# A change to a kernel

A Trainium2 kernel in raw Bass. Each change is traced through the code before it is run; then its result is given, and at the end why.

## The inputs

From the reference program:

~~~python
D_MODEL = 1024
BATCH = 1
SEQ = 1024
DEPTH = 1
DEC_BATCH = 8
DEC_SEQ = 1
PAST_LEN = 4096
PAGE_SIZE = 128
MLA_HEADS = 8
MLA_NOPE = 64
MLA_ROPE = 32
MLA_VDIM = 64
MLA_Q_RANK = 256
MLA_KV_RANK = 128
MLA_SCALE = (MLA_NOPE + MLA_ROPE) ** -0.5
ROPE_THETA = 10000.0
Q_BLOCK = 128
GLA_HEADS = 4
GLA_DK = 64
GLA_DV = 128
GLA_GATE_RANK = 16
GLA_TAU = 16.0
GLA_CHUNK = 64
MLA_WIDTH = MLA_HEADS * MLA_VDIM
GLA_WIDTH = GLA_HEADS * GLA_DV
MIX_WIDTH = MLA_WIDTH + GLA_WIDTH
IN_SPLITS = (MLA_Q_RANK, MLA_KV_RANK, MLA_ROPE, MLA_WIDTH, GLA_HEADS * GLA_DK, GLA_HEADS * GLA_DK, GLA_WIDTH, GLA_GATE_RANK, GLA_WIDTH)
IN_WIDTH = MLA_Q_RANK + MLA_KV_RANK + MLA_ROPE + MLA_WIDTH + 2 * GLA_HEADS * GLA_DK + GLA_WIDTH + GLA_GATE_RANK + GLA_WIDTH
DEEPNORM_ALPHA = (2 * DEPTH) ** 0.25
DEEPNORM_BETA = (8 * DEPTH) ** -0.25
NORM_EPS = 1e-6
kernel_name = "hybrid_mla_gla_deepnorm_adaln_step"
F32 = jnp.float32
~~~

The reference program's inputs, by name, type and shape:

~~~text
x_prompt: float32 [1, 1024, 1024]
x_sample: float32 [8, 1, 1024]
cache_kv_latent: float32 [1, 320, 128, 128]
cache_k_rope: float32 [1, 320, 128, 32]
state_gla: float32 [1, 8, 4, 64, 128]
page_table: int32 [8, 32]
c_prompt: float32 [1, 1024]
c_sample: float32 [8, 1024]
w_ada: float32 [1, 1024, 3072]
b_ada: float32 [1, 3072]
w_in: float32 [1, 1024, 2480]
q_norm_g: float32 [1, 256]
w_uq: float32 [1, 256, 768]
kv_norm_g: float32 [1, 128]
w_uk: float32 [1, 128, 8, 64]
w_uv: float32 [1, 128, 8, 64]
w_gate_up: float32 [1, 16, 256]
b_gate: float32 [1, 256]
gla_norm_g: float32 [1, 4, 128]
w_out: float32 [1, 1024, 1024]
ln_g: float32 [1, 1024]
ln_b: float32 [1, 1024]
~~~

## The kernel

This version passes the check below. Parts that the changes do not touch are left out, as marked.

~~~python
from contextlib import ExitStack
import numpy as np
import concourse.bass as bass
from concourse import mybir
F32 = mybir.dt.float32
F32R = mybir.dt.float32r
I32 = mybir.dt.int32
U8 = mybir.dt.uint8
ALU = mybir.AluOpType
ACT = mybir.ActivationFunctionType
AX_X = mybir.AxisListType.X
P = 128
D = 1024
SEQ = 1024
NB = 8
PAST, PAGE = 4096, 128
H, NOPE, ROPE, VD = 8, 64, 32, 64
QK = NOPE + ROPE
QR, KVR = 256, 128
GH, DK, DV, GR = 4, 64, 128, 16
W_CQ, W_CKV, W_KR, W_GM, W_GQ, W_GK, W_GV, W_GL, W_GG, W_END = (
# ... lines 22 to 24 left out
MLA_SCALE = float(QK) ** -0.5
GLA_SCALE = float(DK) ** -0.5
TAU = 16.0
T = SEQ // P
KT = D // P
CHUNKS = ((0, W_GM), (W_GM, W_GQ), (W_GQ, W_GV), (W_GG, W_END), (W_GV + 256, W_GG), (W_GV, W_GV + 256))
WIDTH = tuple(b - a for a, b in CHUNKS)
NCH = len(CHUNKS)
HALF = SEQ // 2
LEVELS = 7
WIDE = 2
ROWS = 16
SUBS = PAGE // ROWS
# ... lines 38 to 44 stand in the diff
LN_EXP_SET = 6
def shape_constants():
    r = np.arange(P)
    c = {}
    c["ident"] = np.eye(P, dtype=np.float32)
# ... lines 50 to 93 left out
def hybrid_step(nc, a, o):
    with ExitStack() as ctx:
        def sb(name, shape, dt=F32):
            return ctx.enter_context(nc.sbuf_tensor("s_" + name, shape, dt))
# ... lines 98 to 118 left out
        ident = sb("ident", [P, P])
        after = sb("after", [P, P])
# ... lines 121 to 133 left out
        F, F_parts, w_uq = in_turn(("front", [P, 2 * H * QK], F32), ("front_parts", [P, 2 * H * QK], F32R), ("w_uq", [P, 2, H * QK], F32))
# ... lines 135 to 146 left out
        banks = ctx.enter_context(nc.psum_tensor("banks", [P, 8, 512], F32))
        taken = [0]
        def carve(n, *dims, rows=P, at=None, region=None):
            region = C if region is None else region
            start = taken[0] if at is None else at
            taken[0] = start + n
            v = region[0:rows, start:start + n]
            if len(dims) > 1:
                names = "abcd"[:len(dims)]
                v = v.rearrange(f"p ({' '.join(names)}) -> p {' '.join(names)}",
                                **{k: d for k, d in zip(names, dims)})
            return v
# ... lines 159 to 168 left out
        carve(512, region=F)
# ... lines 170 to 222 left out
        S = carve(2 * DV, 2, DV)
# ... lines 224 to 226 left out
        sums_raw = carve((LEVELS + 1) * P, at=taken[0], region=act_flat)
# ... lines 228 to 230 left out
        assert taken[0] <= 4 * SEQ
        LAT, RO = ROWS * KVR, ROWS * ROPE
        def slab(t):
            return z[:, t, W_GV:W_GV + SEQ]
        q_tok = z[:, 1, W_GV:W_GV + H * QK]
        q_rt = z[:, 1, W_GV + H * QK:W_GV + H * (QK + ROPE)]
        Pm = [slab(3), slab(4), slab(0)]
# ... lines 238 to 245 stand in the diff
        qlw = carve(NB * 56, NB, 56)
        qrw = carve(NB * 32, NB, 32)
        o_new = carve(NB * (KVR + 1), NB, KVR + 1, rows=H)
        s_gmT = carve(4 * NB, 4, NB)
        nm = carve(NB * SPLITS, NB, SPLITS)
# ... lines 251 to 258 left out
        assert taken[0] <= MLA_AT + 3 * D, taken[0]
# ... lines 260 to 277 left out
        assert taken[0] <= 2 * LAT
        s_ss = sb("s_ss", [NB, 8])
        w_ukT = carve(H * P, H, P, rows=NOPE)
        assert taken[0] <= MLA_AT
        s_kz = [carve(2 * 256, 2, 256, at=2 * LAT + 512 * i, rows=NB) for i in range(2)]
        zr = z_flat
        taken[0] = 3 * W_END
# ... lines 285 to 292 stand in the diff
        p_s = [carve(P, region=zr) for _ in range(2)]
        pick = carve(2 * (P + 32), 2, P + 32, region=zr)
        assert taken[0] <= FIRST_KEYS[0] * W_END + W_GV
        taken[0] = 4 * W_END
        pTx.append(carve(4 * 4 * 40, 4, 4, 40, region=zr))
        lat.append(carve(LAT, region=zr))
        kro.append(carve(RO, region=zr))
        kroT1 = carve(4 * P, 4, P, region=zr)
        assert taken[0] <= FIRST_KEYS[1] * W_END + W_GV
        taken[0] = FIRST_KEYS[1] * W_END + W_GV + SEQ
        lat.append(carve(LAT, region=zr))
        kro.append(carve(RO, region=zr))
        latT1 = carve(4 * 512, 4, 512, region=zr)
        assert taken[0] <= T * W_END, taken[0]
# ... lines 307 to 315 stand in the diff
        selw = carve(NB * SPLITS * 32, NB, SPLITS, 32, region=zr)
        assert taken[0] <= W_END + W_GV
        taken[0] = W_END + W_GV + SEQ
        wt = carve(NB * SPLITS, NB, SPLITS, region=zr)
        nmin = carve(NB, region=zr)
# ... lines 321 to 324 left out
        o_q = carve(2 * KVR, 2, KVR, region=zr)
        oT_lat = carve(2 * P, 2, P, region=zr)
        assert taken[0] <= 2 * W_END + 680
        pt_i = ctx.enter_context(nc.sbuf_tensor("s_pt", [P, NSTEPS], I32))
        idx = ctx.enter_context(nc.sbuf_tensor("s_idx", [P, NSTEPS], I32))
        idx_half = ctx.enter_context(nc.sbuf_tensor("s_idx_half", [P, 2, NSTEPS], I32))
        z_rf = z_r[:].rearrange("p t n -> p (t n)")
# ... lines 332 to 339 stand in the diff
            [carve(4 * P, 4, P, at=at, region=C_parts), carve(4 * P, 4, P, at=at + 4 * P, region=C_parts)] for at in (LAT + D, D)]
        r_t = carve(D, at=2 * LAT)
        gateP = carve(D, at=2 * LAT + D)
        x_t = carve(D, at=MLA_AT + D)
        y_t = carve(D, at=MLA_AT + 2 * D)
# ... lines 345 to 348 left out
        gateS = zs[:, 0:D]
        g_ln = z_flat[:, LAT3 + LAT:LAT3 + LAT + D]
        b_ln = z_flat[:, 3 * W_END:3 * W_END + D]
        y_samples = z_flat[0:NB, W_GQ:W_GQ + D]
# ... lines 353 to 430 left out
        sc_done = sem("sc_done")
# ... lines 432 to 441 left out
        p_pe = samp("pe_steps")
        PREP = {n: i + 1 for i, n in enumerate((
# ... lines 444 to 447 left out
        f_dm = samp("merge_steps")
        MERGE = {n: i + 1 for i, n in enumerate(("min", "gmin", "d", "selw", "half", "oq", "oT"))}
# ... lines 450 to 452 left out
        p_tabs = samp("tabs")
# ... lines 454 to 466 left out
        f_in = [samp(f"f_in{i}") for i in range(UNITS)]
        f_T = samp("f_T")
        f_Tc = samp("f_Tc")
        f_sc = samp("f_sc")
        f_mx = samp("f_mx")
        f_p = samp("f_p")
        f_pT = samp("f_pT")
        f_pTc = samp("f_pTc")
        f_o = samp("f_o")
        f_oc = samp("f_oc")
# ... lines 477 to 480 left out
        gate_b = sem("gate_b")
# ... lines 482 to 500 left out
        STEPS = [(large, (turns[:v].count("L"),)) if turns[v] == "L" else
# ... lines 502 to 541 left out
        def pieces_before(at):
            return sum(1 for other in PIECES_AT if other < at)
        def projected_before(at):
            return 2 + sum(1 for other in PROJECTED_AT if other < at)
        def turned_before(at):
# ... lines 547 to 552 stand in the diff
            return v.rearrange("p (b two s) -> p b two s", two=2, s=s)
        def keys_then_queries(t, s):
            v = kq[t % 2]
            return bass.AP(v.tensor, v.offset, [v.ap[0], [2 * s, P // s], [256 + s, 2], [1, s]])
# ... lines 557 to 562 left out
        def score_of(s, u):
            return score_bank(s)[:, 512 * u:512 * u + P * (STEPS[s][0] + 1)]
        def weights_of(s, u):
            w = P * (STEPS[s][0] + 1)
# ... lines 567 to 577 left out
        lat_half_rows = a["cache_kv_latent"].rearrange("n (s r) d -> (n s) (r d)", r=ROWS // 2)
# ... lines 579 to 597 left out
        for half in range(2):
# ... lines 599 to 611 left out
        def _(sp):
# ... lines 613 to 634 left out
            sp.dma_start(ada_gate, w_ada[:, :, 2 * D:3 * D]).then_inc(rest_in, 16)
# ... lines 636 to 660 left out
            sp.dma_start(w_uq[:], a["w_uq"].rearrange("(k p) n -> p k n", p=P)).then_inc(uq_in, 16)
            for t in range(T):
                sp.wait_ge(a_copied, 3 * t + 3)
                sp.dma_start(KTh[NOPE:QK, 1:H, P * t:P * t + P],
                             KTh[NOPE:QK, 0:1, P * t:P * t + P].to_broadcast([ROPE, H - 1, P])).then_inc(kr_in, 16)
# ... lines 666 to 669 left out
            with nc.allow_non_contiguous_dma(reason="page numbers"):
                tab = a["page_table"].rearrange("b (c g) -> g (b c)", g=PAGES)
                for g in range(PAGES):
                    sp.dma_start(pt_i[SUBS * g:SUBS * g + SUBS, :], tab[g:g + 1, :].to_broadcast([SUBS, NSTEPS])).then_inc(p_pt, 16)
            sp.wait_ge(p_out, 32)
            sp.wait_ge(S_out, 32)
            sp.dma_start(o_new[:, :, 0:KVR], o["kv_sample"][:, :, 0, :].to_broadcast([H, NB, KVR])).then_inc(p_rows, 16)
            sp.wait_ge(p_pe, PREP["qT"])
# ... lines 678 to 685 left out
            for k in range(KT):
                sp.wait_ge(sc_done, steps_of(T - 1)[k] + 1)
                sp.dma_start(w_out[:, k, :], w_out_rows[:, k, :]).then_inc(w_out_in, 16)
            sp.wait_ge(mixed, N_PAIRS_OF_HEADS)
            sp.dma_start(pick, a["c_pick"]).then_inc(p_tabs, 16)
            sp.wait_ge(f_o, NSTEPS)
            sp.wait_ge(gate_b, 2)
            sp.dma_start(g_ln, a["ln_g"].to_broadcast([P, D])).then_inc(ln_in, 16)
            sp.dma_start(b_ln, a["ln_b"].to_broadcast([P, D])).then_inc(ln_in, 16)
# ... lines 695 to 713 left out
        def _(pool):
# ... lines 715 to 737 left out
                decay_parts(t)
            pool.wait_ge(kv_out, 32)
            pool.wait_ge(a_copied, 3 * T)
            pool.wait_ge(p_norm, 1)
# ... lines 742 to 751 stand in the diff
            def keys_of(pair):
                if pair < 2:
                    pool.wait_ge(p_pe, PREP["qlat"])
                else:
                    pool.wait_ge(p_pe, PREP["kv0"] + pair - 2)
                nc.gpsimd.tensor_tensor(s_kz[pair % 2], zs[:, W_GK:W_GV].unsqueeze(1).to_broadcast([NB, 2, 256]),
                                        own8[:, 2 * pair:2 * pair + 2].unsqueeze(2).to_broadcast([NB, 2, 256]), ALU.mult).then_inc(p_kz, 1)
            for n, i in enumerate(BLOCKS):
                pool.wait_ge(qp_copied, 2 * n + 2)
                q3 = q_tok.rearrange("p (h e) -> p h e", h=H)[:, :, NOPE:QK]
# ... lines 762 to 770 left out
                if n == 0:
# ... lines 772 to 775 left out
                    nc.gpsimd.memset(nm[:, :, HALVES], -NEG).then_inc(p_padded, 1)
# ... lines 777 to 792 left out
            pool.wait_ge(sc_done, LAST_GROUP)
            gather(2)
            pool.wait_ge(p_pe, PREP["o1"])
            pool.wait_ge(p_out, 64)
            gather(0)
            pool.wait_ge(p_pe, PREP["T3"])
            gather(1)
# ... lines 800 to 814 stand in the diff
        @block.scalar
        def _(act):
            act.dma_start(CONSTS[0][0], CONSTS[0][1]).then_inc(ident_in, 16)
            for dst, src in EARLY:
# ... lines 819 to 867 left out
            def latent_norms():
                act.wait_ge(proj_copied, T)
                act.wait_ge(padded, 3)
                for t in range(T):
# ... lines 872 to 875 left out
                    nc.scalar.activation(sq_junk[:, 0:KVR], z[:, t, W_CKV:W_KR], ACT.Square, accum_out=ss[:, 1, t:t + 1]).then_inc(chain_a, 1)
# ... lines 877 to 880 left out
                nc.scalar.activation(sq_junk[0:NB, 0:KVR], zs[:, W_CKV:W_KR], ACT.Square, accum_out=s_ss[:, 1:2]).then_inc(chain_a, 1)
                act.add_instruction(mybir.InstLoadActFuncSet(name=nc.get_next_instruction_name(), act_func_set_id=LN_EXP_SET,
                                                             ins=[], outs=[]))
                nc.scalar.activation(lnss[:, 0, :], ss[:, 0, :], ACT.Ln, bias=eps_t[:], scale=1.0 / QR).then_inc(chain_a, 1)
                nc.scalar.activation(lnss[:, 1, :], ss[:, 1, :], ACT.Ln, bias=eps_t[:], scale=1.0 / KVR).then_inc(chain_a, 1)
                act.wait_ge(chain_a, 2 * T + 2)
                nc.scalar.activation(s_ss[:, 2:3], s_ss[:, 0:1], ACT.Ln, bias=eps_t[0:NB], scale=1.0 / QR).then_inc(chain_a, 1)
                nc.scalar.activation(s_ss[:, 3:4], s_ss[:, 1:2], ACT.Ln, bias=eps_t[0:NB], scale=1.0 / KVR).then_inc(chain_a, 1)
                act.wait_ge(chain_a, 2 * T + 4)
                nc.scalar.activation(rstd, lnss, ACT.Exp, scale=-0.5).then_inc(rstd_ready, 1)
                act.wait_ge(chain_a, 2 * T + 6)
                nc.scalar.activation(s_ss[:, 4:6], s_ss[:, 2:4], ACT.Exp, scale=-0.5).then_inc(p_rstd, 1)
# ... lines 893 to 921 left out
            def latent_out(t):
# ... lines 923 to 928 left out
                nc.scalar.activation(KTh[NOPE:QK, 0, P * t:P * t + P], banks[NOPE:QK, 6, 384:512], ACT.Copy).then_inc(a_copied, 1)
# ... lines 930 to 934 left out
            def latent_values_out(t):
                act.wait_ge(kv_done, t + 1)
                act.wait_ge(kdec_ready, t + 1)
                nc.scalar.activation(z[:, t, W_GQ:W_GV], banks[:, 2, :], ACT.Copy).then_inc(v_copied, 1)
# ... lines 939 to 944 left out
            def soft(t):
                n0 = n_a
                act.wait_ge(zneg_ready, t + 1)
                nc.scalar.activation(zneg, zneg, ACT.Exp).then_inc(chain_a, 1)
                act.wait_ge(chain_a, n0 + 1)
                nc.scalar.activation(zneg, zneg, ACT.Ln, bias=1.0).then_inc(lnz_ready, 1)
                return n0 + 1
            def decay(t, c):
# ... lines 953 to 956 left out
                nc.scalar.activation(es[:, 4 * half:4 * half + 4, hp, :], banks[:, hp, :].rearrange("p (l i) -> p l i", l=4),
                                     ACT.Exp, scale=1.0 / TAU).then_inc(e_ready, 1)
            def decay_rest(t):
                act.wait_ge(cum_done, 5 * t + 5)
                nc.scalar.activation(esuf, banks[:, 7, 0:256], ACT.Exp, scale=1.0 / TAU).then_inc(e_ready, 1)
# ... lines 962 to 969 left out
            def o_stats(t):
# ... lines 971 to 976 left out
                nc.scalar.activation(ss4, ss4, ACT.Ln, bias=eps_t[:], scale=1.0 / DV).then_inc(chain_a, 1)
# ... lines 978 to 980 left out
                nc.scalar.activation(rstd4, ss4, ACT.Exp, scale=-0.5).then_inc(r4_ready, 1)
# ... lines 982 to 987 left out
            def qt_half(n, q):
                act.wait_ge(qt_done, 2 * n + q + 1)
                if n >= len(QTb):
                    act.wait_ge(sc_done, steps_of(BLOCKS[n - len(QTb)])[-1] + 1)
# ... lines 992 to 1039 left out
            def samples_piece(n):
                used = 0
                if n in (PREP["q0"], PREP["q1"]):
                    q = n - PREP["q0"]
                    act.wait_ge(p_pe, n)
                    nc.scalar.activation(sq[:, 384 * q:384 * q + 384], banks[0:NB, 7, 0:384], ACT.Copy, scale=MLA_SCALE).then_inc(p_free, 1)
                if n in (PREP["wT0"], PREP["wT1"]):
                    q = n - PREP["wT0"]
                    act.wait_ge(p_pe, n)
                    nc.scalar.activation(w_ukT[:, 4 * q:4 * q + 4, :], banks[0:NOPE, 7, :].rearrange("p (h r) -> p h r", h=4), ACT.Copy).then_inc(p_free, 1)
                if n in (PREP["o0"], PREP["o1"]):
                    par = n - PREP["o0"]
                    act.wait_ge(p_pe, n)
                    nc.scalar.activation(s_o4[:, par, :], banks[:, 7, 0:256], ACT.Copy).then_inc(p_free, 1)
                if n == PREP["o"]:
                    act.wait_ge(p_pe, n)
                    nc.scalar.activation(s_o, banks[0:NB, 7, :].rearrange("p (t c) -> p t c", t=2), ACT.Copy).then_inc(p_free, 1)
                if n == PREP["wT0"]:
                    act.wait_ge(p_zn, 1)
                    nc.scalar.activation(s_zn, s_zn, ACT.Exp).then_inc(chain_a, 1)
                    act.wait_ge(chain_a, n_a + 1)
                    nc.scalar.activation(s_zn, s_zn, ACT.Ln, bias=1.0).then_inc(p_ln, 1)
                    used = 1
                if n == PREP["qT"]:
                    act.wait_ge(p_la, 1)
                    nc.scalar.activation(s_la, s_la, ACT.Exp).then_inc(p_dec, 1)
                if n == PREP["o"]:
# ... lines 1067 to 1071 left out
                    nc.scalar.activation(s_ss[:, 0:4], s_ss[:, 0:4], ACT.Ln, bias=eps_t[0:NB], scale=1.0 / DV).then_inc(chain_a, 1)
                    act.wait_ge(chain_a, n_a + 5)
                    nc.scalar.activation(s_ss[:, 4:8], s_ss[:, 0:4], ACT.Exp, scale=-0.5).then_inc(p_r4, 1)
# ... lines 1075 to 1095 left out
            def keys_out(n, j):
                act.wait_ge(f_T, turned(n, j))
                if n >= 2:
                    act.wait_ge(f_sc, n - 1)
                if j < 4:
                    nc.scalar.activation(latT(n, j), banks[:, j, :], ACT.Copy).then_inc(f_Tc, 1)
                else:
                    nc.scalar.activation(kroT[n % 2], banks[:, 4, :].rearrange("p (g t) -> p g t", g=4), ACT.Copy).then_inc(f_Tc, 1)
            def weights(n):
                act.wait_ge(f_mx, n + 1)
# ... lines 1106 to 1112 stand in the diff
            def high_mixed(t):
                nc.scalar.activation(m_hi[t % 3], mixT[:, :, P * t:P * t + P], ACT.Copy).then_inc(m_hi_ready, 1)
            for s in range(len(STEPS) + LAG):
                if s == 2:
                    act.wait_ge(gated_T, T)
                    act.wait_ge(S_out, 32)
                for place in (HEAD, TAIL):
                    if place == TAIL:
                        if s == len(STEPS):
                            act.wait_ge(qt_done, 2 * T)
                        if s >= len(STEPS):
                            for j in range(2):
                                keys_out(0, 2 * (s - len(STEPS)) + j)
                        if s >= LAG:
                            transposed_out(s - LAG)
                        if s < len(STEPS):
# ... lines 1129 to 1134 left out
                        qt_half(*TURNED_AT[s, place])
                    if piece_at(s, place):
                        n_a = samples_piece(piece_at(s, place))
            keys_out(0, 4)
# ... lines 1139 to 1166 stand in the diff
            for q in range(2):
# ... lines 1168 to 1174 stand in the diff
            def deviation(n, rows):
                act.wait_ge(y_var, n + 1)
                nc.scalar.activation(lr[0:rows, 0:1], bag[0:rows, 1:2], ACT.Ln, bias=eps_t[0:rows], scale=1.0).then_inc(chain_a, 1)
                act.wait_ge(chain_a, n_a + n + 1)
                nc.scalar.activation(lr[0:rows, 1:2], lr[0:rows, 0:1], ACT.Exp, scale=-0.5).then_inc(y_rstd, 1)
# ... lines 1180 to 1186 left out
        def _(dve):
# ... lines 1188 to 1210 left out
            def modulation_samples(half):
                part, at = slice(4 * half, 4 * half + 4), 4 * half
                nc.vector.tensor_copy(shsT[:, part, :], mt[:, :, 0, 0:NB]).then_inc(chain_d, 1)
                nc.vector.tensor_scalar(scsT[:, part, :], mt[:, :, 1, 0:NB], 1.0, None, ALU.add).then_inc(chain_d, 1)
                dve.wait_ge(chain_d, at + 2)
# ... lines 1216 to 1321 left out
            def scaled(t):
# ... lines 1323 to 1344 left out
                nc.vector.tensor_tensor(kdec[t % 2], esuf, z[:, t, W_GK:W_GV], ALU.mult).then_inc(kdec_ready, 1)
# ... lines 1346 to 1421 left out
            def samples_piece(n):
                used = 0
                if n == PREP["T1"]:
                    dve.wait_ge(p_pe, n)
# ... lines 1426 to 1433 left out
                if n == PREP["gate"]:
                    dve.wait_ge(p_pe, n)
# ... lines 1436 to 1451 left out
                if n == PREP["qT"]:
                    dve.wait_ge(p_pe, n)
# ... lines 1454 to 1459 left out
                if n == PREP["qlat"]:
                    dve.wait_ge(p_pe, n)
                    nc.vector.tensor_copy(qlw[:, :, 24:24 + H], banks[:, 7, 0:64].rearrange("p (h b) -> p b h", h=H)).then_inc(p_free, 1)
                if n == PREP["init"]:
                    dve.wait_ge(p_pe, n)
                    nc.vector.memset(o_new[:, :, KVR:KVR + 1], 1.0)
                    nc.vector.tensor_scalar(nm[0:H, :, HALVES], banks[0:H, 7, 0:NB], -1.0, None, ALU.mult).then_inc(p_free, 1)
                if n == PREP["T2"]:
                    dve.wait_ge(p_pe, n)
# ... lines 1469 to 1473 left out
                if PREP["kv0"] <= n <= PREP["kv3"]:
                    dve.wait_ge(p_pe, n)
                    dve.wait_ge(p_state_in, 32)
                    dve.wait_ge(p_free, PREP["T2"])
                    for b in range(2 * (n - PREP["kv0"]), 2 * (n - PREP["kv0"]) + 2):
                        for hp in range(2):
                            c0 = 256 * (b % 2) + P * hp
# ... lines 1481 to 1486 left out
                if n == PREP["T3"]:
                    dve.wait_ge(p_pe, n)
# ... lines 1489 to 1497 left out
            def largest_scores(s):
                i, heads = STEPS[s]
                c = 2 * (s % 4)
                dve.wait_ge(sc_done, s + 1)
                if i >= PAIRED:
# ... lines 1503 to 1505 left out
                    nc.vector.tensor_reduce(nmx[:, c:c + 1], score_of(s, 0), AX_X, ALU.max, negate=True).then_inc(mx_ready, 1)
                else:
# ... lines 1508 to 1510 left out
                    nc.vector.tensor_reduce(nmx[:, c:c + 2], banks[:, 2 * (s % 2):2 * (s % 2) + 2, 0:P * (i + 1)], AX_X, ALU.max,
                                            negate=True).then_inc(mx_ready, 1)
# ... lines 1513 to 1525 left out
            for s in range(len(STEPS) + 5):
# ... lines 1527 to 1531 left out
                if 0 < s < len(STEPS):
                    n_d = largest_scores(s)
                if 1 <= s <= len(STEPS):
# ... lines 1535 to 1539 left out
                if piece_at(s, TAIL):
                    n_d = samples_piece(piece_at(s, TAIL))
                if s == PIECES_AT[PREP["o"] - 1][0] + 1:
                    samples_gated()
# ... lines 1544 to 1571 stand in the diff
            dve.wait_ge(chain_d, n_d)
            nc.vector.tensor_copy(gbc.rearrange("x (j q) -> x j q", q=H), gmin.unsqueeze(1).to_broadcast([NB, P // H, H])).then_inc(f_dm, 1)
            dve.wait_ge(p_pe, PREP["gT"])
            nc.vector.tensor_copy(nm_all, banks[:, 6, 384:384 + NB]).then_inc(chain_d, 1)
            n_d += 1
            dve.wait_ge(chain_d, n_d)
            nc.vector.tensor_tensor(wt, nm_all.unsqueeze(2).to_broadcast([P, NB, SPLITS]), nm, ALU.subtract).then_inc(f_dm, 1)
            dve.wait_ge(f_w, 1)
            nc.vector.tensor_tensor(selw, wt.unsqueeze(3).to_broadcast([P, NB, SPLITS, 32]),
                                    sel[:].unsqueeze(1).unsqueeze(1).to_broadcast([P, NB, SPLITS, 32]), ALU.mult).then_inc(f_dm, 1)
            dve.wait_ge(p_pe, PREP["sum"])
            for f in range(2):
                nc.vector.reciprocal(rden[:, f:f + 1], banks[:, 6 + f, KVR:KVR + 1]).then_inc(chain_d, 1)
            n_d += 2
            dve.wait_ge(chain_d, n_d)
            for f in range(2):
                nc.vector.tensor_scalar(o_q[:, f, :], banks[:, 6 + f, 0:KVR], rden[:, f:f + 1], None, ALU.mult).then_inc(f_dm, 1)
            dve.wait_ge(p_pe, PREP["oT"])
            nc.vector.tensor_copy(oT_lat, banks[:, 6, 256:512].rearrange("p (f x) -> p f x", f=2)).then_inc(f_dm, 1)
            dve.wait_ge(p_pe, PREP["v"])
# ... lines 1592 to 1600 left out
            for k in range(KT):
                dve.wait_ge(wo_hi, k + 1)
                nc.vector.tensor_tensor(w_out_lo[:, k, :], w_out[:, k, :], w_out_hi[k], ALU.subtract).then_inc(wo_lo, 1)
# ... lines 1604 to 1607 left out
            def added(n, v, cols, gate, product):
# ... lines 1609 to 1616 left out
                for c0 in range(cols.start, cols.stop, 512):
                    q = c0 // 512
                    nc.vector.bn_stats(bst[v, 6 * q:6 * q + 6], r_t[v, c0:c0 + 512]).then_inc(chain_d, 1)
# ... lines 1620 to 1660 left out
        def _(pe):
# ... lines 1662 to 1774 left out
            def latent_rows(t):
# ... lines 1776 to 1781 left out
                nc.tensor.transpose(banks[0:QK, 6, 384:512], z[:, t, W_KR - NOPE:W_GM], ident[:]).then_inc(a_transposed, 1)
# ... lines 1783 to 1791 left out
            def gate_rows(t):
# ... lines 1793 to 1796 left out
                nc.tensor.transpose(banks[0:GR, 7, 256:384], z[:, t, W_GL:W_GG], ident[:]).then_inc(gl_transposed, 1)
# ... lines 1798 to 1828 left out
            def near_products(t, levels):
# ... lines 1830 to 1835 left out
                for n in levels:
                    for hp in range(2):
                        for g in range(4):
                            for par in range(2):
                                rows, c0 = slice(64 * par, 64 * par + 64), P * hp + 32 * g
# ... lines 1841 to 1846 left out
            def far_products(t):
                if t > 0:
                    pe.wait_ge(gated_ready, t)
                for hp in range(2):
                    for par in range(2):
                        rows, c0 = slice(64 * par, 64 * par + 64), P * hp
                        nc.tensor.matmul(banks[0:64, 4 + par, 256 + 64 * hp:320 + 64 * hp], xs[rows, 0, c0:c0 + 64], xs[rows, 0, c0 + 64:c0 + 128],
                                         start=True, stop=True)
                for hp in range(2):
                    for blk in range(2):
                        for par in range(2):
                            rows, c0, at = slice(64 * par, 64 * par + 64), P * hp + 64 * blk, 96 - 32 * blk
# ... lines 1859 to 1910 left out
            def head_scores(s):
# ... lines 1912 to 1921 left out
                last.then_inc(sc_done, 1)
# ... lines 1923 to 2047 left out
            def samples_piece(n):
# ... lines 2049 to 2067 left out
                if n in (PREP["wT0"], PREP["wT1"]):
                    for h in range(4):
                        c0 = NOPE * (4 * (n - PREP["wT0"]) + h)
# ... lines 2071 to 2088 left out
                if PREP["kv0"] <= n <= PREP["kv3"]:
                    pair = n - PREP["kv0"]
                    pe.wait_ge(p_kz, pair + 1)
                    for b in range(2):
                        for h in range(GH):
                            rows = slice(64 * (h % 2), 64 * (h % 2) + 64)
                            c0 = 256 * b + P * (h // 2)
# ... lines 2096 to 2111 left out
                last.then_inc(p_pe, 1)
            def weights_turned(r):
                pe.wait_ge(pn_ready, r + 1)
                for g in range((blocks_of(r) + 3) // 4):
# ... lines 2116 to 2118 left out
                    for b in range(4 * g, min(4 * g + 4, blocks_of(r))):
                        last = nc.tensor.transpose(banks[:, 4 + k0 % 2, P * (b % 4):P * (b % 4) + P], Pm[r % 3][:, P * b:P * b + P], ident[:])
                    last.then_inc(pt_done, 1)
            def bank_of_queries(at):
                if pieces_before(at):
                    pe.wait_ge(p_free, pieces_before(at))
            def piece(at):
                pe.wait_ge(qp_copied, projected_before(at))
# ... lines 2127 to 2133 stand in the diff
                    last = nc.tensor.transpose(banks[:, j, P * r:P * r + P], cached(n, 4 * j + r), ident[:])
                last.then_inc(f_T, 1)
            def rotary_transposed(n):
                if n >= 1:
                    pe.wait_ge(f_Tc, 5 * n)
                for g in range(4):
                    last = nc.tensor.transpose(banks[:, 4, P * g:P * g + P], kro[n % UNITS][:, P * g:P * g + P], ident[:])
                last.then_inc(f_T, 1)
            for s in range(len(STEPS) + LAG):
                if s == 1:
                    pe.wait_ge(S_ready, 2 * T)
                if 0 < s < len(STEPS):
# ... lines 2146 to 2148 left out
                for place in (HEAD, TAIL):
                    if place == TAIL:
# ... lines 2151 to 2156 left out
                        if s >= LAG:
                            r = s - LAG
                            if s == len(STEPS):
# ... lines 2160 to 2167 left out
                    if (s, place) in TURNED_AT:
                        bank_of_queries((s, place))
                        q_transpose(*TURNED_AT[s, place])
                    if piece_at(s, place):
# ... lines 2172 to 2199 stand in the diff
                return nc.tensor.matmul(banks[:, q, :], pick[:, q, 0:P], modB[:], start=True, stop=True)
            def gates_of_samples(q):
                return nc.tensor.matmul(banks[0:32, 2 + q, :], pick[:, q, P:P + 32], modB[:], start=True, stop=True)
            def low_part(t, k):
# ... lines 2204 to 2235 left out
            def all_transposed(n):
                for j in range(4):
                    keys_transposed(n, j)
                rotary_transposed(n)
            for j in range(2):
                keys_transposed(1, j)
            pe.wait_ge(pt_copied, groups(len(STEPS)))
            rotary_transposed(0)
            products(N_PAIRS_OF_HEADS - 1)
            pe.wait_ge(mixed, N_PAIRS_OF_HEADS)
            pe.wait_ge(p_free, PIECES)
            for j in range(2, 4):
# ... lines 2248 to 2279 stand in the diff
                    g = b % 4
                    rows = slice(0, P if c < HALVES else H)
                    values = o_all[:, b, c, :] if c < HALVES else o_new[:, b, :]
                    last = nc.tensor.matmul(banks[32 * g:32 * g + 32, 6 + b // 4, 0:KVR + 1], selw[rows, b, c, :], values,
                                            start=(c == 0), stop=(c == SPLITS - 1))
            last.then_inc(p_pe, 1)
            high_rows(0, 3)
            pe.wait_ge(f_dm, MERGE["oq"])
            for f in range(2):
                last = nc.tensor.transpose(banks[:, 6, 256 + P * f:256 + P * f + P], o_q[:, f, :], ident[:])
            last.then_inc(p_pe, 1)
            high_rows(0, 4)
            pe.wait_ge(f_dm, MERGE["oT"])
# ... lines 2293 to 2296 left out
            last.then_inc(p_pe, 1)
# ... lines 2298 to 2347 left out
~~~

## The check

Each version is built for the chip and then run in the instruction-level simulator with its race detector on. The run must end, and the outputs must be finite and agree with the reference within bounds. A version can fail by a data race, a semaphore race, a deadlock, NaN or inf, wrong values, a read of memory that it has not written, or a refusal by the build. The simulator fills memory that was never written with NaN and refuses most reads of bytes that still belong to an earlier tile. The race detector takes semaphore waits and drains, with what follows from them, as order. Queue order serves between TensorE's matmuls and transposes, except in the row-tile case below; on another engine it does not order a compute instruction's write after an earlier compute instruction's read, whatever the distance. It also counts as data races, when nothing orders them, two engines on one PSUM bank and 32-partition quadrant, reads included; two matmuls from different row tiles of one tiling mode into one bank and quadrant; and two Pool instructions in which different Q7 cores both read or both write the same 16 partitions, the cores being counted from each operand's start partition. A wait on an engine's compute instruction covers its earlier compute instructions. Most reads of SBUF or PSUM bytes last written under another tensor's name are refused, padding included.

## Change 1, to the kernel above

~~~diff
--- before.py
+++ after.py
@@ -38,7 +38,8 @@
 PAGES = P // SUBS
 HALVES = PAST // (P * ROWS)
 NSTEPS = NB * HALVES
-UNITS = 5
+UNITS = 6
+IN_HALVES = (2, 3)
 SPLITS = HALVES + 1
 CN = 8448
 NEG = -1.0e30
@@ -238,8 +239,9 @@
         PTb = [slab(t).rearrange("p (j s) -> p j s", j=T) for t in (5, 6, 7)]
         MLA_AT = 2 * LAT + 2 * RO
         taken[0] = MLA_AT
-        QTb = [z[0:QK, 2, W_GV:W_GV + H * P].rearrange("p (h s) -> p h s", h=H), sb("qt1", [QK, H, P]),
-               carve(H * P, H, P, rows=QK), sb("qt3", [QK, H, P])]
+        qt1, qt3 = sb("qt1", [P, H * P]), sb("qt3", [P, H * P])
+        QTb = [v.rearrange("p (h s) -> p h s", h=H) for v in
+               (z[0:QK, 2, W_GV:W_GV + H * P], qt1[0:QK], carve(H * P, rows=QK), qt3[0:QK])]
         nmx = carve(8)
         rsum = carve(8)
         rinv = carve(8)
@@ -285,8 +287,8 @@
         lat = [carve(LAT, at=LAT * i) for i in range(2)]
         kro = [carve(RO, at=2 * LAT + RO * i) for i in range(2)]
         EARLY_SLABS = (1, 2)
-        lat.append(None)
-        kro.append(w_uq[:].rearrange("p k n -> p (k n)")[:, 0:RO])
+        lat += [None, None]
+        kro += [w_uq[:].rearrange("p k n -> p (k n)")[:, 0:RO], carve(RO, at=MLA_AT)]
         FIRST_KEYS = (3, 5)
         taken[0] = 3 * W_END
         pTx = [carve(4 * 4 * 40, 4, 4, 40, region=zr)]
@@ -307,9 +309,11 @@
         kroT0 = z[:, 0, W_GM:W_GQ].rearrange("p (g s) -> p g s", g=4)
         def latT(n, j):
             return slab(FIRST_KEYS[j // 2])[:, 512 * (j % 2):512 * (j % 2) + 512] if n % 2 == 0 else latT1[:, j, :]
+        def half_of(u, half):
+            return slab(EARLY_SLABS[half]) if u == 2 else (qt1, qt3)[half][:]
         def cached(n, r):
             u, c0 = n % UNITS, KVR * r
-            return slab(EARLY_SLABS[c0 // SEQ])[:, c0 % SEQ:c0 % SEQ + KVR] if u == 2 else lat[u][:, c0:c0 + KVR]
+            return half_of(u, c0 // SEQ)[:, c0 % SEQ:c0 % SEQ + KVR] if u in IN_HALVES else lat[u][:, c0:c0 + KVR]
         kroT = [kroT0, kroT1]
         taken[0] = W_GQ
         o_all = carve(NB * HALVES * (KVR + 1), NB, HALVES, KVR + 1, region=zr)
@@ -332,8 +336,8 @@
         def slab_r(t):
             return z_r[:, t, W_GV:W_GV + SEQ]
         LAT3, LAT4 = 4 * W_END + 640, FIRST_KEYS[1] * W_END + W_GV + SEQ
-        w_out_hi = [slab_r(EARLY_SLABS[0]), slab_r(EARLY_SLABS[1]), slab_r(FIRST_KEYS[0]), slab_r(FIRST_KEYS[1]),
-                    z_rf[:, LAT3:LAT3 + D], z_rf[:, LAT3 + D:LAT3 + LAT], z_rf[:, LAT4:LAT4 + D], z_rf[:, LAT4 + D:LAT4 + LAT]]
+        w_out_hi = [z_rf[:, LAT3:LAT3 + D], z_rf[:, LAT3 + D:LAT3 + LAT], z_rf[:, LAT4:LAT4 + D], z_rf[:, LAT4 + D:LAT4 + LAT],
+                    slab_r(FIRST_KEYS[0]), slab_r(FIRST_KEYS[1]), slab_r(EARLY_SLABS[0]), slab_r(EARLY_SLABS[1])]
         FREE_AT = 2 * W_END + 680
         m_hi = [carve(KT * P, KT, P, at=RO, region=F_parts), carve(KT * P, KT, P, at=LAT, region=C_parts), carve(KT * P, KT, P, at=0, region=C_parts)]
         m_lo = [[carve(4 * P, 4, P, at=FREE_AT, region=z_rf), carve(4 * P, 4, P, at=0, region=F_parts)]] + [
@@ -547,6 +551,8 @@
             return 2 + sum(1 for other in TURNED_AT if other < at)
         def out_bank(t):
             return (4, 0, 2)[t % 3]
+        def scores_of(n):
+            return banks[:, 5, 0:P] if n % 2 == 0 else banks[:, 6, 256:256 + P]
         def gla_out(h):
             return banks[:, 4 + h % 2, P * (h // 2):P * (h // 2) + P]
         def halves_of(v, s):
@@ -742,10 +748,10 @@
             nc.gpsimd.tensor_copy(s_kr4, s_kr.unsqueeze(1).to_broadcast([NB, 4, ROPE])).then_inc(p_norm, 1)
             def gather(n):
                 at = bass.IndirectOffsetOnAxis(ap=idx[:, n:n + 1], axis=0)
-                if n % UNITS == 2:
-                    for half, t in enumerate(EARLY_SLABS):
+                if n % UNITS in IN_HALVES:
+                    for half in range(2):
                         at_half = bass.IndirectOffsetOnAxis(ap=idx_half[:, half, n:n + 1], axis=0)
-                        nc.gpsimd.indirect_dma_start(slab(t), None, lat_half_rows, at_half).then_inc(f_in[2], 16)
+                        nc.gpsimd.indirect_dma_start(half_of(n % UNITS, half), None, lat_half_rows, at_half).then_inc(f_in[n % UNITS], 16)
                 else:
                     nc.gpsimd.indirect_dma_start(lat[n % UNITS], None, lat_rows, at).then_inc(f_in[n % UNITS], 16)
                 nc.gpsimd.indirect_dma_start(kro[n % UNITS], None, kro_rows, at).then_inc(f_in[n % UNITS], 16)
@@ -800,15 +806,16 @@
             pool.wait_ge(mixed, N_PAIRS_OF_HEADS - 3 * H // 2)
             for v in pTx:
                 nc.gpsimd.memset(v, 0.0).then_inc(p_padded, 1)
+            pool.wait_ge(sc_done, len(STEPS))
+            gather(3)
             pool.wait_ge(pv_done, N_PAIRS_OF_HEADS)
-            for n in range(3, UNITS):
+            for n in range(4, UNITS):
                 gather(n)
             for n in range(UNITS, NSTEPS):
                 pool.wait_ge(f_o, n - UNITS + 1)
-                pool.wait_ge(f_mx, n - 3)
                 gather(n)
             pool.wait_ge(m_hi_ready, 1)
-            pool.wait_ge(f_o, 13)
+            pool.wait_ge(f_T, 5 * 15)
             for half in range(2):
                 nc.gpsimd.tensor_tensor(m_lo[0][half], mixT[:, 4 * half:4 * half + 4, 0:P], m_hi[0][:, 4 * half:4 * half + 4, :],
                                         ALU.subtract).then_inc(m_lo_first, 1)
@@ -1106,7 +1113,7 @@
                 if n >= 2:
                     act.wait_ge(f_pT, n - 1)
                 b, c = divmod(n, HALVES)
-                nc.scalar.activation(p_s[n % 2], banks[:, 5, 0:P], ACT.Exp, bias=nm[:, b, c:c + 1],
+                nc.scalar.activation(p_s[n % 2], scores_of(n), ACT.Exp, bias=nm[:, b, c:c + 1],
                                      accum_out=o_all[:, b, c, KVR:KVR + 1]).then_inc(f_p, 1)
             def high_out(k):
                 nc.scalar.activation(w_out_hi[k], w_out[:, k, :], ACT.Copy).then_inc(wo_hi, 1)
@@ -1139,28 +1146,28 @@
             act.wait_ge(mixed, N_PAIRS_OF_HEADS)
             for j in range(5):
                 keys_out(1, j)
-            weights(0)
-            for n in range(NSTEPS):
-                if n + 2 < NSTEPS:
-                    for j in range(5):
-                        keys_out(n + 2, j)
-                if n + 1 < NSTEPS:
-                    weights(n + 1)
-                if n == NSTEPS - 4:
+            for n in range(2):
+                weights(n)
+            for n in range(2, NSTEPS, 2):
+                for j in range(5):
+                    keys_out(n, j)
+                for j in range(5):
+                    keys_out(n + 1, j)
+                weights(n)
+                if n == NSTEPS - 2:
                     high_mixed(0)
-                if n == NSTEPS - 3:
                     act.wait_ge(w_out_in, 16 * KT)
-                    act.wait_ge(f_o, 13)
-                    act.wait_ge(f_sc, 15)
-                    for k in range(4):
-                        high_out(k)
-                if n == NSTEPS - 2:
-                    act.wait_ge(f_o, 14)
-                    high_out(4)
-                    high_out(5)
-                    act.wait_ge(f_o, 15)
-                    high_out(6)
-                    high_out(7)
+                    high_out(0)
+                weights(n + 1)
+            act.wait_ge(f_o, 12)
+            for k in range(1, 4):
+                high_out(k)
+            act.wait_ge(f_sc, 15)
+            high_out(4)
+            high_out(5)
+            act.wait_ge(f_o, 15)
+            high_out(6)
+            high_out(7)
             act.wait_ge(f_dm, MERGE["d"])
             nc.scalar.activation(wt, wt, ACT.Exp).then_inc(f_w, 1)
             act.wait_ge(gate_b, 2)
@@ -1168,7 +1175,6 @@
                 nc.scalar.activation(gateP[:, 512 * q:512 * q + 512], banks[:, q, :], ACT.Copy).then_inc(gate_bc, 1)
                 nc.scalar.activation(gateS[:, 512 * q:512 * q + 512], banks[0:NB, 2 + q, :], ACT.Copy).then_inc(gate_bc, 1)
             high_mixed(1)
-            act.wait_ge(f_o, NSTEPS)
             high_mixed(2)
             act.wait_ge(sproj_done, NCH + 1)
             nc.scalar.activation(y_samples, banks[0:NB, 6:8, :].rearrange("p b n -> p (b n)"), ACT.Copy).then_inc(gate_bc, 1)
@@ -1544,28 +1550,33 @@
             def largest(n):
                 b, c = divmod(n, HALVES)
                 dve.wait_ge(f_sc, n + 1)
-                nc.vector.tensor_reduce(nm[:, b, c:c + 1], banks[:, 5, 0:P], AX_X, ALU.max, negate=True).then_inc(f_mx, 1)
+                nc.vector.tensor_reduce(nm[:, b, c:c + 1], scores_of(n), AX_X, ALU.max, negate=True).then_inc(f_mx, 1)
             def weights_out(n):
-                dve.wait_ge(f_pT, n + 1)
+                if n % 2 == 0:
+                    dve.wait_ge(f_pT, n + 2)
                 if n >= 2:
                     dve.wait_ge(f_o, n - 1)
                 nc.vector.tensor_copy(pTx[n % 2][:, :, :, 0:H],
-                                      banks[:, 6, 0:P].rearrange("p (g r q) -> p g r q", g=4, r=4)).then_inc(f_pTc, 1)
-            def values_out(n):
-                b, c = divmod(n, HALVES)
-                dve.wait_ge(f_o, n + 1)
-                nc.vector.tensor_copy(o_all[:, b, c, 0:KVR], banks[:, 7, 0:KVR]).then_inc(f_oc, 1)
+                                      banks[:, 6, P * (n % 2):P * (n % 2) + P].rearrange("p (g r q) -> p g r q", g=4, r=4)).then_inc(f_pTc, 1)
+            def values_out(b):
+                dve.wait_ge(f_o, HALVES * (b + 1))
+                nc.vector.tensor_copy(o_all[:, b, :, 0:KVR], banks[:, 7, 0:HALVES * KVR].rearrange("p (c x) -> p c x", c=HALVES)).then_inc(f_oc, 1)
             dve.wait_ge(mixed, N_PAIRS_OF_HEADS)
             largest(0)
+            largest(1)
             dve.wait_ge(p_padded, 7)
-            for n in range(NSTEPS):
+            for b in range(NB):
+                n = HALVES * b
                 weights_out(n)
-                if n + 1 < NSTEPS:
-                    largest(n + 1)
-                if n + 1 == NSTEPS:
+                weights_out(n + 1)
+                if b + 1 < NB:
+                    largest(n + 2)
+                else:
                     dve.wait_ge(f_mx, NSTEPS)
                     nc.vector.tensor_reduce(nmin, nm, AX_X, ALU.min).then_inc(f_dm, 1)
-                values_out(n)
+                values_out(b)
+                if b + 1 < NB:
+                    largest(n + 3)
             dve.wait_ge(p_pe, PREP["minT"])
             nc.vector.tensor_reduce(gmin, banks[0:NB, 6, 256:256 + P].rearrange("x (j q) -> x q j", q=H), AX_X, ALU.min).then_inc(chain_d, 1)
             n_d += 1
@@ -2127,7 +2138,7 @@
                 pe.wait_ge(qt_copied, turned_before(at))
                 samples_piece(piece_at(*at))
             def keys_transposed(n, j):
-                pe.wait_ge(f_in[n % UNITS], (48 if n % UNITS == 2 else 32) * (n // UNITS + 1))
+                pe.wait_ge(f_in[n % UNITS], (48 if n % UNITS in IN_HALVES else 32) * (n // UNITS + 1))
                 if n >= 1:
                     pe.wait_ge(f_Tc, 5 * (n - 1) + j + 1)
                 for r in range(4):
@@ -2172,28 +2183,31 @@
                         piece((s, place))
             def scores(n):
                 pe.wait_ge(f_Tc, 5 * n + 5)
-                if n >= 1:
-                    pe.wait_ge(f_p, n)
+                if n >= 2:
+                    pe.wait_ge(f_p, n - 1)
+                    if n % 2 == 1:
+                        pe.wait_ge(f_pTc, n - 1)
                 for r in range(4):
                     for g in range(4):
-                        nc.tensor.matmul(banks[32 * g:32 * g + 32, 5, 0:P], qlw[:, n // HALVES, 24 - H * r:56 - H * r],
+                        nc.tensor.matmul(scores_of(n)[32 * g:32 * g + 32], qlw[:, n // HALVES, 24 - H * r:56 - H * r],
                                          latT(n, g)[:, P * r:P * r + P], start=(r == 0), stop=False)
                 for g in range(4):
-                    last = nc.tensor.matmul(banks[32 * g:32 * g + 32, 5, 0:P], qrw[:, n // HALVES, :], kroT[n % 2][:, g, :], start=False, stop=True)
+                    last = nc.tensor.matmul(scores_of(n)[32 * g:32 * g + 32], qrw[:, n // HALVES, :], kroT[n % 2][:, g, :], start=False, stop=True)
                 last.then_inc(f_sc, 1)
             def weights_transposed(n):
-                pe.wait_ge(f_p, n + 1)
-                if n >= 1:
-                    pe.wait_ge(f_pTc, n)
-                nc.tensor.transpose(banks[:, 6, 0:P], p_s[n % 2], ident[:]).then_inc(f_pT, 1)
+                if n % 2 == 0:
+                    pe.wait_ge(f_p, n + 2)
+                    if n >= 2:
+                        pe.wait_ge(f_pTc, n)
+                nc.tensor.transpose(banks[:, 6, P * (n % 2):P * (n % 2) + P], p_s[n % 2], ident[:]).then_inc(f_pT, 1)
             def weighted(n):
                 pe.wait_ge(f_pTc, n + 1)
-                if n >= 1:
-                    pe.wait_ge(f_oc, n)
+                if n >= HALVES and n % HALVES == 0:
+                    pe.wait_ge(f_oc, n // HALVES)
                 for r in range(4):
                     for g in range(4):
                         window = pTx[n % 2][:, g, :, :].rearrange("p r q -> p (r q)")[:, 32 * r:32 * r + 32]
-                        last = nc.tensor.matmul(banks[32 * g:32 * g + 32, 7, 0:KVR], window,
+                        last = nc.tensor.matmul(banks[32 * g:32 * g + 32, 7, KVR * (n % HALVES):KVR * (n % HALVES) + KVR], window,
                                                 cached(n, 4 * g + r), start=(r == 0), stop=(r == 3))
                 last.then_inc(f_o, 1)
             def gates_of_prompt(q):
@@ -2248,32 +2262,35 @@
                 keys_transposed(1, j)
             rotary_transposed(1)
             scores(0)
-            for n in range(NSTEPS):
-                if n + 2 < NSTEPS:
-                    all_transposed(n + 2)
-                if n == NSTEPS - 2:
-                    pe.wait_ge(p_tabs, 16)
-                    pe.wait_ge(f_Tc, 5 * NSTEPS)
-                    gates_of_prompt(0)
-                if n == NSTEPS - 1:
-                    gates_of_samples(0)
+            scores(1)
+            for n in range(0, NSTEPS - 2, 2):
+                all_transposed(n + 2)
+                all_transposed(n + 3)
                 weights_transposed(n)
-                if n + 1 < NSTEPS:
-                    scores(n + 1)
-                if n == NSTEPS - 2:
-                    gates_of_prompt(1).then_inc(gate_b, 1)
-                if n == NSTEPS - 1:
-                    gates_of_samples(1).then_inc(gate_b, 1)
-                    pe.wait_ge(f_dm, MERGE["min"])
-                    nc.tensor.transpose(banks[0:NB, 6, 256:256 + P], nmin, ident[:]).then_inc(p_pe, 1)
+                weights_transposed(n + 1)
+                scores(n + 2)
                 weighted(n)
+                weighted(n + 1)
+                scores(n + 3)
+            pe.wait_ge(p_tabs, 16)
+            pe.wait_ge(f_Tc, 5 * NSTEPS)
+            gates_of_prompt(0)
+            gates_of_samples(0)
+            gates_of_prompt(1).then_inc(gate_b, 1)
+            weights_transposed(NSTEPS - 2)
+            weights_transposed(NSTEPS - 1)
+            gates_of_samples(1).then_inc(gate_b, 1)
+            pe.wait_ge(f_dm, MERGE["min"])
+            nc.tensor.transpose(banks[0:NB, 6, 256:256 + P], nmin, ident[:]).then_inc(p_pe, 1)
+            weighted(NSTEPS - 2)
+            weighted(NSTEPS - 1)
             high_rows(0, 0)
             pe.wait_ge(f_dm, MERGE["gmin"])
             nc.tensor.transpose(banks[:, 6, 384:384 + NB], gbc, ident[0:NB, 0:NB]).then_inc(p_pe, 1)
             high_rows(0, 1)
             high_rows(0, 2)
             pe.wait_ge(f_dm, MERGE["selw"])
-            pe.wait_ge(f_oc, NSTEPS)
+            pe.wait_ge(f_oc, NB)
             pe.wait_ge(p_rows, 16)
             for c in range(SPLITS):
                 for b in range(NB):
~~~

### Trace

1. Hunks in order.
 - Constants: UNITS 5→6, IN_HALVES=(2,3).
 - qt1/qt3 become [P, H*P] tensors; QTb takes rows 0:QK.
 - lat[3] becomes None; kro[3] is at MLA_AT in C; later appends give lat[4], lat[5].
 - half_of/cached: unit 3 lives in qt1/qt3.
 - w_out_hi is reordered.
 - scores_of: bank 5 for even n, bank 6 columns 256:384 for odd n.
 - gather: halves for units 2 and 3.
 - Pool: gather(3) after all sc_done; the f_mx wait goes; m_lo waits on f_T 75.
 - ACT: units in pairs; high_out order; the f_o NSTEPS wait goes.
 - DVE: largest, weights_out and values_out in pairs or per sample.
 - PE: keys_transposed count, scores, weights_transposed, weighted, main loop, f_oc NB.

2. Sizes. PAGE 128, ROWS 16, SUBS 8, PAGES 16, HALVES = 4096/2048 = 2, NSTEPS 16. LAT 2048, RO 512 floats. MLA_AT = 5120. One half of a latent unit is 1024 floats; qt1 is 128×1024, so it fits. qt1 formerly held [96, 8, 128], the same bytes per partition, so SBUF does not grow. `carve(H * P, rows=QK)` with no further dims gives a 2-D slice, and the list then rearranges it.

3. Unit list. lat = [C, C, None, None, zr, zr]; kro = [C, C, w_uq, C at MLA_AT, zr, zr]. `lat += [None, None]` stands before the two appends, so LAT3 (4*W_END+640 past pTx) is lat[4] and LAT4 is lat[5]. pTx: 4*4*40 = 640, consistent with LAT3. `carve(RO, at=MLA_AT)` sets taken[0]; the later line `taken[0] = 3 * W_END` resets it.

4. kro[3] overlays C[5120:5632], whose tenant before it is QTb[2] (carve(H*P) at MLA_AT, 1024 floats, rows 0:96). QTb[1], [2], [3] are read by score matmuls. Pool waits `sc_done, len(STEPS)` before gather(3), so all score reads are done, and ACT's writes to QTb precede those. x_t sits at MLA_AT+D = 6144, beyond 5632. nmx follows QTb at 6144. Closed.

5. Gathers of units 4 and 5 wait pv_done, and 5 and 4 before were units 3, 4 in the same storage. lat[4]/lat[5] have the former addresses. kro likewise. f_in has UNITS semaphores. Gather(3) needs idx_half column 3; idx_half is [P, 2, NSTEPS], computed in lines left out, but unit 2 used n = 2, 7, 12 before and now 2, 3, 8, 9, 14, 15. Whether the hidden line fills all columns does not show; the shape spans all.

6. Refill: `for n in range(6, 16)`: wait f_o ≥ n−5, meaning weighted(n−6) done. Unit n%6 latent reads: keys_transposed(n−6) and weighted(n−6), both PE before that f_o. kro: rotary_transposed(n−6), earlier on PE. So the removed f_mx wait guards nothing on these buffers. idx columns are only read. Closed by `last.then_inc(f_o, 1)`.
 f_in counts: units 2, 3 get three DMAs, 48; n//6+1 multiples. Two gathers on one f_in are separated by f_o, which follows PE's wait for the full count. Closed.

7. PE main loop, n=0: all_transposed(2), (3); W(0), W(1); scores(2); weighted 0, 1; scores(3). keys_transposed(n,j) waits f_Tc 5(n−1)+j+1: bank j of unit n−1 copied. For n=3: f_Tc 11+j, so keys_out(2,j). ACT: weights(0), weights(1), keys_out(2,0..4), keys_out(3,..), weights(2), weights(3).
 keys_out(2) waits f_sc ≥ 1, keys_out(3) f_sc ≥ 2: scores(0), scores(1) were issued before. weights(0) needs f_mx 1, DVE largest(0) after f_sc 1. keys_out(n) writes latT parity n%2, whose last reader is scores(n−2), f_sc n−1. Closed.
 rotary_transposed(n) waits f_Tc 5n, bank 4 of unit n−1. Good.

8. weights_transposed(0): f_p ≥ 2, so scores bank 6 columns were read by weights(1) and largest(1). Even n writes bank 6 0:128, odd 128:256, odd scores at 256:384. Collisions on bank 6:
 - Transpose(0), (1) against ACT weights(1): f_p 2.
 - Transposes against DVE largest(1): f_mx 2 reached ACT, then f_p 2.
 - DVE weights_out(0) waits f_pT 2, so both transposes are finished. weights_out(1) carries no f_pT wait but DVE has waited already.
 - scores(2), even, bank 5: waits f_p ≥ 1. Runs while DVE reads bank 6. Fine.
 - scores(3), bank 6: f_p ≥ 2, f_pTc ≥ 2: DVE's two copies done. Before it comes weighted, in bank 7.
 - next transposes (2), (3): f_p ≥ 4 and f_pTc 2. Fine.
 Between scores(1) at the start and earlier bank 6 users: the prelude waits mixed and p_free PIECES, and DVE's largest waits f_sc.

9. scores on bank 6 in row tiles: K is full 128 in qlw rows, so column tiles only. start clears bank × quadrant bits; the transposed weights in columns 0:256 are complete data, not accumulating. scores(3) accumulates r=0..3 then rotary without other PE writes in between. Bank 7 weighted: start=(r==0) per g clears bits of the whole bank 7 quadrant; window columns KVR*(n%2); weighted(0) is complete before weighted(1), so data remain. Closed.

10. Bank 7 reads: values_out(b) waits f_o 2(b+1) and copies 256 columns. weighted(2) waits f_oc ≥ 1. o_all[:, b, :, 0:KVR] is [P,2,128], matching in shape. f_oc total NB=8. PE waits 8.
 DVE waits: weights_out(n≥2) waits f_o n−1, i.e. weighted(n−2) of pTx parity. Satisfied.

11. Deadlock by hand, b=0: DVE largest(0), (1), weights_out(0), (1) [f_pT 2 ← PE ← f_p 2 ← ACT weights(0,1) ← f_mx 2]. PE before the transposes needs all_transposed(2), (3): f_Tc up to 15 for rotary(3) (keys_out(2) complete), after weights(1). Good. Then DVE largest(2) needs f_sc 3: scores(2) needs f_Tc 15 and f_p 1. DVE values_out(0) needs f_o 2: weighted(0) f_pTc 1, weighted(1) f_pTc 2, given. largest(3): scores(3) needs f_Tc 20, ACT keys_out(3). ACT weights(2) needs f_mx 3, f_pT 1; its next weights(3) f_mx 4. PE next: all_transposed(4) waits f_Tc 16+j; f_in[4]; (5). rotary(5) needs f_Tc 25: keys_out(4), after ACT weights(3). f_sc 3 present. Then unit 6 transposes need gather(6), f_o 1. Unit 7 f_o 2. Loop n=4: units 6, 7, f_o is 4. Good.
 p_s parity: weights(n) waits f_pT n−1. Good.

12. Tail. Loop runs n=0..12; last trip transposes 14, 15, W(12, 13), scores(14), weighted 12, 13, scores(15). Then gates: gates_of_prompt write banks 0, 1, after f_Tc 80; gates_of_samples banks 2, 3. `pick` via p_tabs. W(14, 15): f_p 16. ACT: n=14: keys_out 14, 15, weights(14), high_mixed(0), high_out(0), weights(15). high_out(0) needs w_out_in 128; it writes LAT3, first half of lat[4].

13. Does any pending reader use lat[4] then? Unit 4 holds n=4, 10 (16 is out of range). weighted(10) is f_o 11. high_out(0) has no f_o wait.ACT has passed f_mx ≥ 15, which DVE's largest(14) raised after weights_out(13) waited f_o ≥ 12. So weighted(10) is done and ordered. high_out(1..3) wait f_o 12: lat[4] and lat[5] (n=5, 11) are free. high_out(4, 5) overwrite the even latT slabs 3 and 5 after f_sc 15, scores(14). high_out(6, 7) overwrite slabs 1 and 2, unit 2, n=14, after f_o 15. Closed.

14. Removed f_o NSTEPS before high_mixed(2). m_hi[2] is C 0:1024, lat[0]: n=0, 6, 12, needing f_o 13. m_hi[1] is in lat[1]: n=13, f_o 14. ACT has already waited f_o 15, so both hold; under five units the last tenant of lat[0] was n=15, hence the old wait.

15. m_lo[0][1] covers F 0:512, kro[2], read last by rotary_transposed(14). Increments of f_T are five per unit, in unit order up to the prelude's interleaving, so 75 is rotary(14). m_lo[0][0] at 2*W_END+680 lies below slab(2) at W_GV = 1440 (ends at 1192). Closed.

16. gateP at 2*LAT+D = 5120 now overlays kro[3]; unit 3's last n is 15. Its rotary transpose precedes `gates_of_prompt(1).then_inc(gate_b, 1)` on PE, and ACT waits gate_b 2. Closed.

17. nmin: the transpose into bank 6 256:384 comes after MERGE["min"], behind DVE's weights_out(14, 15) reads, and after PE's f_p 16, which covers ACT's weights(15). DVE's min needs f_mx 16 only. weighted(14) waits f_oc 7, already raised by values_out(6). Then values_out(7), then DVE's minT wait. No cycle.

18. New bank 6 tenancy by scores(1), before any f_p: PE has waited mixed and p_free PIECES, and f_Tc 10 from ACT after its own mixed wait. The earlier bank 6 readers are in lines left out; the printed waits cover what is visible.

19. Weighing: no fault was found. The riskiest new access is high_out(0) into lat[4] without its own f_o wait, closed by `dve.wait_ge(f_o, n - 1)` through f_mx; next is bank 6 shared by odd scores and the transposes, closed by `pe.wait_ge(f_pTc, n - 1)` and `pe.wait_ge(f_p, n + 2)`. The Trainium skill's PSUM page treats a collision per bank and quadrant, and that is what these waits respect. The forecast is a pass, with the left-out idx_half and w_out_lo lines as the remaining uncertainty.

Verdict before the run: it passes the check (chance of passing: 80 in 100).

### Result

The version passed the check. It also gave the right result on a Trainium2 chip.

## Why change 1 passed

A near version failed with a data race:

~~~text
PsumBankConflict: PSUM bank conflict (core 0): DVE READ(banks) and the earlier PE WRITE(banks) both use PSUM bank 6, partitions 0-31, and nothing orders them: the earlier instruction is PE instruction #3553 and engine DVE is only synchronized with PE instructions through #3552.
Prior Instruction I-7850 :  PE Matmult out=[dt.float32@banks_set+3200:[[4096, 128], [1, 128]]] in=[dt.float32@s_ident_set:[[128, 128], [1, 128]], dt.float32@s_z_set+8208:[[19840, 128], [1, 128]]] start_tensor_calc=True stop_tensor_calc=True is_transpose=True tile_size=(128, 128) tile_position=(0, 0)  update:S[samp_f_pT]++1
[cut]
~~~

From that version to this one:

~~~diff
--- before.py
+++ after.py
@@ -1553,5 +1553,6 @@
                 nc.vector.tensor_reduce(nm[:, b, c:c + 1], scores_of(n), AX_X, ALU.max, negate=True).then_inc(f_mx, 1)
             def weights_out(n):
-                dve.wait_ge(f_pT, n + 1)
+                if n % 2 == 0:
+                    dve.wait_ge(f_pT, n + 2)
                 if n >= 2:
                     dve.wait_ge(f_o, n - 1)
~~~

The easiest place to break was bank 6, which now holds both transposed weights of a pair (columns 0:128 and 128:256) and the odd scores (256:384). PE issues `weights_transposed(n)` and `weights_transposed(n + 1)` back to back, while DVE copies the even half first. `dve.wait_ge(f_pT, n + 2)` on even n makes that copy wait for both transposes; the odd copy follows on the same engine.

The near version waited `f_pT, n + 1`. The message's PE write is at 3200 = 6 × 512 + 128, the odd half, and DVE was synchronized only through #3552, while the write is #3553. So DVE read bank 6 with the odd transpose unordered. The columns are disjoint, but the rule, from the message and the Trainium skill's PSUM page, is by bank and 32-partition quadrant, not address.

The reverse direction is held by `pe.wait_ge(f_p, n + 2)` and `pe.wait_ge(f_pTc, n)` before the next pair, and by `pe.wait_ge(f_pTc, n - 1)` before odd scores: scores(3) needs 2, both copies of the first pair.

The trace in hindsight. The forecast was right. Step 8 decided it: "DVE weights_out(0) waits f_pT 2, so both transposes are finished" is exactly what the near version lacked. 

Recounts agree, among them `f_T` 75 = 5 × 15, `f_Tc` 80 = 5 × 16, and step 13's `f_o` 12 reaching `high_out(0)` through `f_mx` 15. Step 19 ranks the `high_out(0)` access first and, for bank 6, quotes the `f_pTc` and `f_p` waits without the `f_pT` wait.

Steps 5, 18 and 19 leaned on left-out lines: the `idx_half` fill, earlier bank 6 readers and `w_out_lo`. The pass settles those doubts for the simulator, and the chip's right result showed no harm there.

To carry over. When two PE outputs are moved into one PSUM bank and 32-partition quadrant and issued back to back, check that the first reader on another engine waits for the last of them, even where the columns are disjoint.
